# A change to a kernel

A Trainium2 kernel in raw Bass. Each change is traced through the code before it is run; then its result is given, and at the end why.

## The inputs

From the reference program:

~~~python
D_MODEL = 1024
BATCH = 1
SEQ = 1024
DEPTH = 1
HEAD_DIM = 64
NSA_HEADS = 8
NSA_KV_HEADS = 2
NSA_GROUP = NSA_HEADS // NSA_KV_HEADS
CMP_LEN = 32
CMP_STRIDE = 16
CMP_HIDDEN = 256
SEL_BLOCK = 64
SEL_TOPN = 16
NSA_WINDOW = 512
SEL_QBLK = 64
FORCE_SCORE = 1e4
DIL_PAIRS = ((128, 1), (512, 4), (2048, 16))
N_DIL_GROUPS = 3
DIL_HEADS_PER_GROUP = 4
DIL_HEADS = N_DIL_GROUPS * DIL_HEADS_PER_GROUP
QBLK = 128
NUM_BUCKETS = 32
REL_MAX_DIST = 2048
N_BIAS_HEADS = NSA_HEADS + DIL_HEADS
N_EXPERT_GROUPS = 4
EXPERTS_PER_GROUP = 8
N_EXPERTS = N_EXPERT_GROUPS * EXPERTS_PER_GROUP
TOPK_IN_GROUP = 2
D_EXPERT = 512
MOE_ROW_BLOCK = 256
RMS_EPS = 1e-6
NSA_Q_W = NSA_HEADS * HEAD_DIM
NSA_KV_W = 3 * 2 * NSA_KV_HEADS * HEAD_DIM
NSA_GATE_W = 3 * NSA_HEADS
DIL_QKV_W = 3 * DIL_HEADS * HEAD_DIM
MERGE_W = 2 * D_MODEL
IN_W = NSA_Q_W + NSA_KV_W + NSA_GATE_W + DIL_QKV_W + MERGE_W
NSA_OUT_W = NSA_HEADS * HEAD_DIM
DIL_OUT_W = DIL_HEADS_PER_GROUP * HEAD_DIM
def setup_inputs(seed: int = 0) -> dict:
    key = jax.random.key(seed)
    ks = jax.random.split(key, 24)
    def nrm(k, shape, s):
        return jax.random.normal(k, shape, jnp.float32) * s
    return {
        "x": nrm(ks[0], (BATCH, SEQ, D_MODEL), 1.0),
        "c": nrm(ks[1], (BATCH, D_MODEL), 1.0),
        "rel_bias": nrm(ks[2], (NUM_BUCKETS, N_BIAS_HEADS), 0.2),
        "ada_w": nrm(ks[3], (DEPTH, D_MODEL, 6 * D_MODEL), D_MODEL ** -0.5),
        "ada_b": nrm(ks[4], (DEPTH, 6 * D_MODEL), 0.01),
        "norm1": 1.0 + nrm(ks[5], (DEPTH, D_MODEL), 0.02),
        "norm2": 1.0 + nrm(ks[6], (DEPTH, D_MODEL), 0.02),
        "w_in": nrm(ks[7], (DEPTH, D_MODEL, IN_W), D_MODEL ** -0.5),
        "cmp_pos": nrm(ks[8], (DEPTH, 2, CMP_LEN, HEAD_DIM), 0.1),
        "cmp_w1": nrm(ks[9], (DEPTH, 2, CMP_LEN * HEAD_DIM, CMP_HIDDEN), (CMP_LEN * HEAD_DIM) ** -0.5),
        "cmp_w2": nrm(ks[10], (DEPTH, 2, CMP_HIDDEN, HEAD_DIM), CMP_HIDDEN ** -0.5),
        "w_up_nsa": nrm(ks[11], (DEPTH, NSA_OUT_W, D_MODEL), NSA_OUT_W ** -0.5),
        "w_up_dil": nrm(ks[12], (DEPTH, DIL_OUT_W, D_MODEL), DIL_OUT_W ** -0.5),
        "w_o": nrm(ks[13], (DEPTH, D_MODEL, D_MODEL), D_MODEL ** -0.5),
        "router_wg": nrm(ks[14], (DEPTH, D_MODEL, N_EXPERT_GROUPS), D_MODEL ** -0.5),
        "router_bg": nrm(ks[15], (DEPTH, N_EXPERT_GROUPS), 0.01),
        "router_we": nrm(ks[16], (DEPTH, D_MODEL, N_EXPERTS), D_MODEL ** -0.5),
        "router_be": nrm(ks[17], (DEPTH, N_EXPERTS), 0.01),
        "exp_w1": nrm(ks[18], (DEPTH, N_EXPERTS, D_MODEL, D_EXPERT), D_MODEL ** -0.5),
        "exp_w3": nrm(ks[19], (DEPTH, N_EXPERTS, D_MODEL, D_EXPERT), D_MODEL ** -0.5),
        "exp_w2": nrm(ks[20], (DEPTH, N_EXPERTS, D_EXPERT, D_MODEL), D_EXPERT ** -0.5),
        "norm_f": 1.0 + nrm(ks[21], (D_MODEL,), 0.02),
    }
def setup_inputs(seed=0):
    import zlib
    import numpy as np
    out = dict(_drawn_inputs(seed))
    spreads = {}
    factors = {'norm1': 2.962,
     'router_bg': 60.8,
     'router_be': 13.49,
     'norm_f': 7.519,
     'norm2': 2.945,
     'cmp_pos': 3.398}
    for name, (base, spread) in spreads.items():
        noise = np.random.default_rng([zlib.crc32(name.encode()), seed]).standard_normal(out[name].shape)
        drawn = base * np.exp(spread * noise) if base else spread * noise
        out[name] = __import__('jax').numpy.asarray(drawn.astype(out[name].dtype))
    for name, factor in factors.items():
        out[name] = (out[name] * factor).astype(out[name].dtype)
    return out
~~~

## The kernel

This version passes the check below. Parts that the changes do not touch are left out, as marked.

~~~python
from contextlib import ExitStack
import numpy as np
import concourse.bass as bass
from concourse import mybir
ALU = mybir.AluOpType
ACT = mybir.ActivationFunctionType
F32 = mybir.dt.float32
I32 = mybir.dt.int32
U32 = mybir.dt.uint32
AX = mybir.AxisListType.X
P = 128
BANK = 512
D = 1024
KD = D // P
S = 1024
NT = S // P
DH = 64
NSA_H, NSA_KV = 8, 2
DIL_G, DIL_H = 3, 4
# ... lines 20 to 23 left out
CMP_LEN, CMP_STRIDE, CMP_HID = 32, 16, 256
NC = (S - CMP_LEN) // CMP_STRIDE + 1
LP = CMP_LEN // 2
# ... lines 27 to 29 left out
KE = DE // P
# ... lines 31 to 40 left out
C_GATE = C_KV + 6 * P
C_DIL = C_GATE + 3 * NSA_H
DILW = DIL_G * DIL_H * DH
C_MERGE = C_DIL + 3 * DILW
IN_W = C_MERGE + 2 * D
R_Q, R_CK, R_CV, R_SK, R_WK, R_DQ = 0, 512, 640, 768, 896, 1024
# ... lines 47 to 52 left out
BIASW = _at
# ... lines 54 to 60 left out
def shape_constants():
# ... lines 62 to 86 left out
    rows = np.concatenate([
# ... lines 88 to 99 left out
        self.sem, self.n = sem, 0
# ... lines 101 to 106 left out
class Core:
    def __init__(self, nc, ctx, args):
        self.nc, self.ctx, self.stage, self.stage_sems = nc, ctx, ctx, []
# ... lines 110 to 113 left out
        self.psum = ctx.enter_context(nc.psum_tensor("psum", [P, 8, BANK], F32))
# ... lines 115 to 126 left out
        self.d_qk = dram("d_qk", (R_ALL, S))
# ... lines 128 to 130 left out
    def sbuf(self, ctx, name, shape, dt=F32):
        return ctx.enter_context(self.nc.sbuf_tensor("sb_" + name, shape, dt))
    def sem(self, name):
        sem = self.stage.enter_context(self.nc.semaphore(name))
        self.stage_sems.append(sem.num)
        return sem
# ... lines 137 to 151 left out
def settle(eng, passed):
    eng.sem_inc(passed, 1)
ADA_AT = (0, D, BANK, D + BANK)
def stage_condition_and_norm(k, hT, room, oT, hold, vD, ahead):
    nc = k.nc
    with ExitStack() as mem:
        k.stage = mem
# ... lines 159 to 168 left out
        brow = [ahead.b_sel[1][i // 2][:, BANK * (i % 2):BANK * (i % 2 + 1)] for i in range(3)]
        flat = (oT[:, :, :].rearrange("p a b -> p (a b)"), hold.all[:, :],
                vD[:, :, :, :, :].rearrange("p g t h d -> p (g t h d)"))
        whole = [f[:, 0:KD * BANK].rearrange("p (k n) -> p k n", k=KD) for f in flat]
        rest = [flat[i][:, KD * BANK:KD * BANK * 3 // 2].rearrange("p (k n) -> p k n", k=KD // 2) for i in (0, 2)]
# ... lines 174 to 177 left out
        (s_mask, s_vecps, s_vecT, s_cond, s_wide, s_bps, s_brow, s_ss, s_var, s_std, s_rstd, s_xn, s_tr, s_evd, s_eva,
         s_rowps, s_row, s_cols, s_sums, s_modA, s_out) = (k.sem("a_" + n) for n in (
             "mask", "vecps", "vecT", "cond", "cond_wide", "bias_ps", "brow", "ss", "var", "std", "rstd", "xn",
             "transposed", "evac_dve", "evac_act", "mod_row_ps", "mod_row", "mod_cols", "sums", "modA", "modulated"))
        nbias = -(-BIASW // BANK)
        bias_cols = [slice(i * BANK, min(BIASW, (i + 1) * BANK)) for i in range(nbias)]
        by_dve = lambda c: c % 2 == 0
        evacs = [(sum(by_dve(n) for n in range(c + 1)), sum(not by_dve(n) for n in range(c + 1))) for c in range(2 * NT)]
        B_BIAS, B_ROW, B_COL = (2, 3, 0), (1, 2, 3, 1), (0, 2)
        block = k.block(mem)
        def evacuate(copy, c):
            t, half = divmod(c, 2)
            return copy(hT[:, 4 * half:4 * half + 4, t * P:(t + 1) * P],
                        k.psum[:, 4 + c % 4, :].rearrange("p (k c) -> p k c", k=4))
        @block.sync
        def _(sp):
            xv = k.x[0].rearrange("(t p) d -> p t d", p=P)
            ada_w = k.ada_w[0].rearrange("(k p) n -> p k n", p=P)
            for t in range(NT):
                sp.dma_start(xs[:, t, :], xv[:, t, :]).then_inc(s_x[t], 16)
            for i in range(3):
                sp.dma_start(whole[i], ada_w[:, :, ADA_AT[i]:ADA_AT[i] + BANK]).then_inc(s_ada[i], 16)
            for i in range(2):
# ... lines 201 to 207 stand in the diff
            pool.wait_ge(s_mask, 1)
            pool.memset(relb[:, HEADS:], 0.0).then_inc(s_mask, 1)
            for i, cols in enumerate(bias_cols):
                pool.wait_ge(s_brow, (1, 2, 4)[i // 4])
                pool.dma_start(k.d_bias[:, cols], brow[i // 4][G * (i % 4):G * (i % 4) + HEADS, 0:cols.stop - cols.start]
                               ).then_inc(k.s_brow_out, 16)
            pool.wait_ge(k.s_brow_out, 16 * nbias)
        @block.scalar
        def _(act):
            vw = lambda ap: ap.rearrange("a (k p) -> (a k) p", p=P)
            act.dma_start(k.const[:, :], k.c_small).then_inc(s_const, 16)
# ... lines 219 to 234 left out
            def copies(t):
                for c in (2 * t, 2 * t + 1):
                    if not by_dve(c):
                        act.wait_ge(s_tr, c + 1)
                        evacuate(act.copy, c).then_inc(s_eva, 1)
# ... lines 240 to 254 left out
            act.wait_ge(s_eva, evacs[-1][1])
            act.wait_ge(s_evd, evacs[-1][0])
# ... lines 257 to 261 left out
        def _(dve):
# ... lines 263 to 266 left out
            for i in range(4):
# ... lines 268 to 275 left out
                for c in range(4 * i, 4 * i + 4):
                    if by_dve(c):
                        dve.wait_ge(s_tr, c + 1)
                        evacuate(dve.tensor_copy, c).then_inc(s_evd, 1)
# ... lines 280 to 287 left out
            def row(i):
# ... lines 289 to 292 left out
            def modulation(part):
                sh, sc = slice(4 * part, 4 * part + 4), slice(8 + 4 * part, 12 + 4 * part)
                dve.wait_ge(s_cols, 2 * part + 2)
                dve.tensor_tensor(k.mod[:, sh], k.psum[:, B_COL[part], sh], k.vecT[:, 24 + 4 * part:28 + 4 * part], ALU.add
                                  ).then_inc(s_sums, 1)
                dve.tensor_tensor(k.mod[:, sc], k.psum[:, B_COL[part], sc], k.vecT[:, 32 + 4 * part:36 + 4 * part], ALU.add
                                  ).then_inc(s_sums, 1)
                dve.wait_ge(s_sums, 2 * part + 2)
# ... lines 301 to 311 left out
            dve.wait_ge(s_evd, evacs[-1][0])
            dve.wait_ge(s_eva, evacs[-1][1])
# ... lines 314 to 317 left out
        def _(pe):
# ... lines 319 to 321 left out
            def turn(t):
                pe.wait_ge(s_xn, t + 1)
                for c in (2 * t, 2 * t + 1):
                    if c >= 4:
                        pe.wait_ge(s_evd if by_dve(c - 4) else s_eva, evacs[c - 4][0 if by_dve(c - 4) else 1])
# ... lines 327 to 375 left out
RUNS = (
    (C_Q, P, R_Q, 2, SCALE),
    (C_KV, P, R_CK, 1, 1.0),
    (C_KV + 2 * P, 2 * P, R_SK, 1, 1.0),
    (C_DIL, P, R_DQ, 3, SCALE),
    (C_DIL + DILW, P, R_DK, 3, 1.0),
)
RV = 2 * P + 3 * NSA_H
def dilated_tokens(group, slot):
    if group == 0:
        return lambda h: h[:, slot * P:(slot + 1) * P]
    if group == 1:
        r, b = divmod(slot, 2)
        return lambda h: h[:, 512 * b + r:512 * b + r + 509:4]
    return lambda h: h[:, slot:slot + 8 * (P - 1) + 1:8]
def spread_bias(eng, k, s_tab):
    rows = lambda seg, head, start, dims: bass.AP(k.d_bias.tensor, head * BIASW + SEG[seg][0] + start, dims)
    n = 0
    for dst, seg, head, heads, w in ((k.d_sel, "sel", 0, NSA_H, S), (k.d_win, "win", 0, NSA_H, WIN_TILES * P),
                                     (k.d_dtab[0], "d0", 8, DIL_H, 2 * P), (k.d_dtab[1], "d1", 12, DIL_H, 2 * P),
                                     (k.d_dtab[2][:, :, 0:P], "d2", 16, DIL_H, P)):
        eng.dma_start(dst, rows(seg, head, P - 1, [[BIASW, heads], [-1, P], [1, w]])).then_inc(s_tab, 16)
        n += 16
    for h in range(NSA_H):
        eng.dma_start(k.d_cmp[h].rearrange("(a b) v -> b a v", a=8)[:, :, 0:119],
# ... lines 401 to 412 stand in the diff
        graw = ahead.graw
        kT2 = spare[:, 0:4, :].rearrange("p (a h) t -> p a h t", a=2)
        blk = ahead.keys_all[:, 0:2 * LP * NSA_KV * NC].rearrange("p (a l c) -> p a l c", a=2, l=LP)
        act1 = ahead.gelu
# ... lines 417 to 444 stand in the diff
                    sp.dma_start(ahead.keys[DH * x:DH * (x + 1), br, :, :],
                                 k.d_qk[row:row + P, :].rearrange("(h d) t -> d h t", d=DH)).then_inc(ahead.s_keys, 16)
# ... lines 447 to 453 stand in the diff
        @block.gpsimd
# ... lines 455 to 467 stand in the diff
            pool.wait_ge(s_kT, 64)
            for kv in range(2):
                for lp in range(LP):
                    src = kT2[:, kv, :, 2 * lp:2 * lp + CMP_STRIDE * (NC - 1) + 1:CMP_STRIDE]
# ... lines 472 to 533 stand in the diff
                    dve.wait_ge(s_o, 1)
                    for x in range(2):
                        dve.tensor_copy(kc[DH * x:DH * (x + 1), x, :], k.psum[0:DH, 0, 0:NSA_KV * NC]).then_inc(s_out, 1)
                    dve.wait_ge(s_o, 2)
                    dve.tensor_copy(vc[0:NC, :, 0:DH], k.psum[0:NC, 2, 0:NSA_KV * DH].rearrange("p (h d) -> p h d", d=DH)
                                    ).then_inc(s_out, 1)
                if n % 2 == 1:
# ... lines 541 to 579 stand in the diff
                            for lp in range(LP):
                                mm = pe.matmul(k.psum[:, 2 * kv + hc, 0:NSA_KV * NC],
# ... lines 582 to 588 stand in the diff
                                       start=(hc == 0), stop=(hc == 1))
                    mm.then_inc(s_o, 1)
                    pe.wait_ge(s_gelu, 4)
                    for h in range(NSA_KV):
                        for hc in range(2):
                            mm = pe.matmul(k.psum[0:NC, 2, h * DH:(h + 1) * DH], act1[:, 1, hc, h * NC:(h + 1) * NC],
                                           w2c[:, 1, hc, :], start=(hc == 0), stop=(hc == 1))
                    mm.then_inc(s_o, 1)
class Ahead:
    def __init__(self, k, ctx, hold):
        self.keys_all = hold.all[:, 0:2 * NSA_KV * S]
        self.keys = self.keys_all.rearrange("p (b h t) -> p b h t", b=2, h=NSA_KV)
# ... lines 601 to 605 left out
        self.gelu = hold.rest[:, 480:480 + 4 * NSA_KV * NC].rearrange("p (a c n) -> p a c n", a=2, c=2)
        self.graw = hold.rest[:, 1024:1024 + NT * 3 * NSA_H].rearrange("p (t h) -> p t h", t=NT)
        self.wq = [self.b_sel[0][x][:, :].rearrange("p (k c) -> p k c", k=KD) for x in range(2)]
        self.s_wq = [k.sem(f"b_w{i}") for i in range(2)]
# ... lines 610 to 619 left out
class Turns:
    def __init__(self, steps, banks):
        self.banks = banks
        self.chunks, self.engine, self.count = [], [], []
        done = {0: 0, 1: 0}
# ... lines 625 to 640 left out
def stage_nsa(k, vS, gates, kc, vc, o_nsa, q, ahead, turned):
    assert S // 64 <= 16
    nc = k.nc
    with ExitStack() as mem:
        k.stage = mem
# ... lines 646 to 670 left out
        OUT = 7
        before = [sum(2 * len(kinds) for _, _, kinds in steps[:s]) for s in range(NS + 1)]
# ... lines 673 to 691 left out
        def _(pe):
            pe.wait_ge(s_keys, 64)
            for s in range(NS + 2):
# ... lines 695 to 727 left out
                if 0 <= v < NS:
# ... lines 729 to 731 left out
                    for c, part in turns.chunks[v]:
                        pe.wait_ge(s_copied[turns.engine[c]], turns.count[c])
                        for pos, (x, n, j) in enumerate(part):
                            kind = kinds[n]
                            col = (3 * x + kind) * (DH + 1)
# ... lines 737 to 743 left out
        def _(act):
            def copy(c, part):
                n = len(part) * P
                act.wait_ge(s_turned, c + 1)
                if c >= TURNED:
                    act.wait_ge(s_summed, turns.step_of(c - TURNED) + 1)
                act.copy(turned[c % TURNED][:, 0:n], k.psum[:, 4 + c % 3, 0:n]).then_inc(s_cact, 1)
# ... lines 751 to 766 left out
        def _(dve):
            dve.wait_ge(s_clear, 4)
            for s in range(NS + 3):
                v = s - 3
                if 0 <= v and v % 2 == 1:
# ... lines 772 to 774 left out
                    sums = k.psum[:, OUT, 0:6 * (DH + 1)].rearrange("p (a d) -> p a d", d=DH + 1)
                    dve.wait_ge(s_summed, v + 1)
                    dve.tensor_scalar(den, sums[:, :, DH], 0.5, None, ALU.max).then_inc(s_small, 1)
# ... lines 778 to 788 left out
                if s < NS:
# ... lines 790 to 792 left out
                    for x in range(2):
                        for n, kind in enumerate(kinds):
# ... lines 795 to 799 left out
                            src = k.psum[:, 2 * x:2 * x + 2, :].rearrange("p a b -> p (a b)")[:, off:off + w]
# ... lines 801 to 821 left out
def stage_dilated(k, vD, spare, turned, hold):
    nc = k.nc
    with ExitStack() as mem:
        k.stage = mem
        sb = lambda n, s, d=F32: k.sbuf(mem, "e_" + n, s, d)
        SETS = DIL_G * DIL_H // 2
# ... lines 828 to 831 left out
        stage = [sb(f"stage{n}", [P, NT, 2, DH + 2]) for n in range(SETS)]
        probs = [[sb(f"probs{i}{x}", [P, BANK]) for x in range(2)] for i in range(3)]
        s_in = [k.sem(f"e_in{n}") for n in range(SETS)]
        (s_passed, s_scores, s_biased, s_probs, s_turned, s_cact, s_cdve, s_summed, s_staged, s_store) = (
            k.sem("e_" + n) for n in ("passed", "scores", "biased", "probs", "turned", "copied_act", "copied_dve",
                                      "summed", "staged", "store"))
# ... lines 838 to 864 left out
        def _(sp):
            def load(n):
                i, g = sets[n]
                r = DIL_H * DH * g + P * i
                sp.dma_start(q[n][:, :], k.d_qk[R_DQ + r:R_DQ + r + P, :]).then_inc(s_in[n], 16)
                sp.dma_start(keys[n][:, :], k.d_qk[R_DK + r:R_DK + r + P, :]).then_inc(s_in[n], 16)
# ... lines 871 to 878 left out
            for n, (i, g) in enumerate(sets):
# ... lines 880 to 884 left out
                rows = k.d_dil[g, :, 2 * i:2 * i + 2, :]
# ... lines 886 to 898 left out
        def _(pe):
            for s in range(NS + 2):
# ... lines 901 to 913 left out
                if 0 <= v < NS:
                    for c, part in turns.chunks[v]:
# ... lines 916 to 919 left out
                        for pos, (x, m, j) in enumerate(part):
                            col = (2 * m + j) * P
# ... lines 922 to 925 left out
                if 0 <= v < NS:
# ... lines 927 to 930 left out
                    for c, part in turns.chunks[v]:
                        pe.wait_ge(s_copied[turns.engine[c]], turns.count[c])
                        for pos, (x, m, j) in enumerate(part):
                            col = (2 * m + x) * (DH + 1)
# ... lines 935 to 941 left out
        def _(act):
            def copy(c, part):
                w = len(part) * P
                act.wait_ge(s_turned, c + 1)
                if c >= TURNED:
                    act.wait_ge(s_summed, turns.step_of(c - TURNED) + 1)
                act.copy(turned[c % TURNED][:, 0:w], k.psum[:, 4 + c % 2, 0:w]).then_inc(s_cact, 1)
# ... lines 949 to 993 left out
class Hold:
# ... lines 995 to 1003 left out
        self.s_w = [k.sem(f"g_w{i}") for i in range(2)]
        self.s_u = [k.sem(f"g_u{i}") for i in range(2)]
    def load_gates(self, eng, k, c):
        w_in = k.w_in[0].rearrange("(k p) n -> p k n", p=P)
        for g in range(2):
            col = C_MERGE + g * D + c * P
# ... lines 1010 to 1015 left out
def stage_merge(k, hT, oT, o_nsa, sg, mT, g1row, g2row, w_o, hold, s_wo):
    nc = k.nc
    with ExitStack() as mem:
        k.stage = mem
        sb = lambda n, s, d=F32: k.sbuf(mem, "g_" + n, s, d)
        HB = BANK // 2
# ... lines 1022 to 1031 left out
        s_dl, s_v, s_ew, s_sum, s_tr, s_eva, s_evd = (k.sem("g_" + n) for n in (
# ... lines 1033 to 1067 left out
        def _(dve):
# ... lines 1069 to 1097 left out
            def products(u):
# ... lines 1099 to 1101 left out
                for kk in range(KD):
                    if kk:
                        dve.wait_ge(s_acc, KD * u + kk)
                    col = k.cond[:, kk:kk + 1]
                    (dve.scalar_tensor_tensor(acc[u % 4][:, :], ada[:, kk, :], col, acc[u % 4][:, :], ALU.mult, ALU.add)
                     if kk else dve.tensor_scalar(acc[u % 4][:, :], ada[:, 0, :], col, None, ALU.mult)).then_inc(s_acc, 1)
            def modulation(u):
                g, part_ = divmod(u, 4)
                dve.wait_ge(s_modps, u + 1)
                if g in (0, 3):
                    if u == 0:
                        dve.wait_ge(s_gb, 32)
                    dst = (g2row if g else g1row)[:, part_ * HB:(part_ + 1) * HB]
# ... lines 1115 to 1219 left out
def stage_out(k, mT, g1row, w_o, x2, logits, s_wo, room):
    nc = k.nc
    with ExitStack() as mem:
        k.stage = mem
# ... lines 1224 to 1236 left out
        s_store = [k.sem(f"h_store{i}") for i in range(2)]
# ... lines 1238 to 1332 left out
        def _(act):
            for t in range(NT + 1):
                if t < NT:
                    col = slice(t, t + 1)
# ... lines 1337 to 1342 left out
                if t >= 1:
# ... lines 1344 to 1347 left out
                    for kk in range(4, KD):
                        act.activation(h2T[u % 2][:, kk, :], k.psum[:, 5, (kk - 4) * P:(kk - 3) * P], ACT.Identity,
                                       scale=k.modA[:, 1, kk:kk + 1], bias=k.mod[:, 24 + kk:25 + kk]).then_inc(s_ha, 1)
NBIG, CAPB, CAPS = 12, P, P // 2
# ... lines 1352 to 1354 left out
RING = 10
# ... lines 1356 to 1360 left out
def stage_moe(k, rows, logits, g2row):
    nc = k.nc
    with ExitStack() as mem:
        k.stage = mem
# ... lines 1365 to 1370 left out
        hT = sb("hT", [P, KE, P])
# ... lines 1372 to 1404 left out
        both = scratch(NT + 1, NE)
# ... lines 1406 to 1411 left out
        late, moved, base = scratch(NT, NE), scratch(NT, NE), scratch(NT, NE)
        pick = scratch(2, NT, NE)
        dest, quot, unit, row = (scratch(2, NT) for _ in range(4))
# ... lines 1415 to 1418 left out
        (s_v, s_exp, s_dv, s_hot, s_rank, s_onehots, s_slots, s_idx, s_be, s_nf) = (k.sem("m_" + n) for n in (
            "dve", "exp", "dexp", "onehots", "rank_ps", "slot_onehots", "slots_ps", "slots", "blocks", "norm_f"))
        s_w = [k.sem(f"m_w{i}") for i in range(RING)]
        s_g = [k.sem(f"m_gathered{i}") for i in range(2)]
        s_st, s_zeroed = k.sem("m_summed"), k.sem("m_zeroed")
        (s_turned, s_xT, s_gu, s_silu, s_hid, s_y, s_ys, s_g2) = (k.sem("m_" + n) for n in (
            "turned", "xT", "gate_up", "silu", "hidden", "y", "ys", "g2half"))
# ... lines 1426 to 1483 left out
        def _(pool):
            halves = k.d_xn.rearrange("s (h d) -> (s h) d", h=2)
            sums = k.d_sum.rearrange("s (h d) -> (s h) d", h=2)
# ... lines 1487 to 1490 left out
            def add(b):
                r = order[b]
                pool.wait_ge(s_ys, b + 1)
                if b >= 1:
                    pool.wait_ge(s_st, 16 * b)
                settle(pool, s_passed)
                if isbig[b]:
                    pool.indirect_dma_start(k.d_sum, bass.IndirectOffsetOnAxis(ap=idx_big[:, r:r + 1], axis=0),
                                            ys[b % 2][:, :], None, bounds_check=S - 1, oob_is_err=False, compute_op=ALU.add
                                            ).then_inc(s_st, 16)
                else:
                    pool.indirect_dma_start(sums, bass.IndirectOffsetOnAxis(ap=idx_small[:, r - NBIG:r - NBIG + 1], axis=0),
                                            ys[b % 2][:, 0:BANK], None, bounds_check=2 * (S - 1 + 1) - 1, oob_is_err=False,
                                            compute_op=ALU.add).then_inc(s_st, 16)
# ... lines 1505 to 1548 left out
        def _(act):
# ... lines 1550 to 1553 left out
            def modulate(dst, w, done):
                for kk in range(KD):
                    src = (k.psum[:, 2 + kk // 4, (kk % 4) * P:(kk % 4 + 1) * P] if w == CAPB else
# ... lines 1557 to 1592 left out
        def _(dve):
# ... lines 1594 to 1598 left out
            v.inc(tt(dl, lg, gmax.unsqueeze(2).to_broadcast([P, NT, NG]), ALU.subtract)); v.wait(dve)
# ... lines 1600 to 1615 left out
            tt(dv, top[:, :, 1], top[:, :, 0], ALU.subtract).then_inc(s_dv, 1)
# ... lines 1617 to 1634 left out
            v.inc(stt(key, cnt, float(NE), const(K_E32, NE), ALU.mult, ALU.subtract)); v.wait(dve)
# ... lines 1636 to 1656 left out
            v.inc(tt(delta, ostart, off, ALU.subtract)); v.wait(dve)
            v.inc(tt(delta, delta, spill, ALU.add))
            v.inc(tt(late, prior, spill.unsqueeze(1).to_broadcast([P, NT, NE]), ALU.add)); v.wait(dve)
            v.inc(ts(late, late, 0.0, None, ALU.is_ge))
            v.inc(tt(base, prior, off.unsqueeze(1).to_broadcast([P, NT, NE]), ALU.add)); v.wait(dve)
            v.inc(tt(moved, late, delta.unsqueeze(1).to_broadcast([P, NT, NE]), ALU.mult)); v.wait(dve)
# ... lines 1663 to 1669 left out
            v.inc(ts(unit, unit, ROUND, None, ALU.subtract)); v.wait(dve)
# ... lines 1671 to 1685 left out
            pairs = lambda src, half, lo, hi: src[halves[half], lo:hi].rearrange("p (b two) -> p b two", two=2)[:, :, half]
# ... lines 1687 to 1705 left out
            for half in range(2):
                part = slice(CAPS * half, CAPS * (half + 1))
                dve.tensor_copy(g2half[part, :], g2row[part, BANK * half:BANK * (half + 1)]).then_inc(s_g2, 1)
            dve.wait_ge(s_g2, 2)
            for b in range(NE):
                for half in range(2):
# ... lines 1712 to 1715 left out
                    tt(hT[:, 2 * half:2 * half + 2, 0:width[b]], up, sg[half][:, :, 0:width[b]], ALU.mult
                       ).then_inc(s_hid, 1)
# ... lines 1718 to 1727 left out
            dve.sem_inc(s_oys, 1)
            dve.wait_ge(s_st, 16 * NE)
            n = extra(dve)
            with dve.If(n > 0):
                with dve.Fori(0, NOVER) as i:
                    with dve.If(i < n):
                        for half in range(2):
                            dve.wait_ge(s_osilu, 2 * i + (half + 1))
                            up = k.psum[:, half, :].rearrange("p (c g n) -> p c g n", c=2, g=2)[:, :, 1, :]
                            tt(hT[:, 2 * half:2 * half + 2, :], up, sg[half][:, :, :], ALU.mult).then_inc(s_ohid, 1)
# ... lines 1738 to 1743 left out
            for t in range(NT + 1):
# ... lines 1745 to 1747 left out
                if t >= 1:
                    u, col = t - 1, slice(t - 1, t)
                    dve.wait_ge(s_std, u + 1)
                    dve.reciprocal(rstd[:, col], std[:, col]).then_inc(s_rstd, 1)
                    dve.wait_ge(s_rstd, u + 1)
                    stt(ya[u], ya[u], rstd[:, col], nf, ALU.mult, ALU.mult).then_inc(s_fin, 1)
        @block.tensor
        def _(pe):
# ... lines 1756 to 1769 left out
            def turn(src, w, done):
# ... lines 1771 to 1773 left out
                tr.then_inc(done, 1)
            def gate_up(c, w, x, views):
                for which in range(2):
                    col = (2 * (c % 2) + which) * w
# ... lines 1778 to 1797 left out
            for b in range(NE):
                views = [gate_w(slot_of(b, 0)), gate_w(slot_of(b, 1))]
                pe.wait_ge(s_xT, b + 1)
                pe.wait_ge(s_w[slot_of(b, 0)], loads(b, 0))
                pe.wait_ge(s_w[slot_of(b, 1)], loads(b, 1))
                for c in range(KE):
                    if c % 2 == 0 and b >= 1:
                        pe.wait_ge(s_hid, 2 * (b - 1) + c // 2 + 1)
# ... lines 1806 to 1814 left out
                pe.wait_ge(s_w[slot_of(b, 2)], loads(b, 2))
                for c in range(KE):
                    if c % 2 == 0:
                        pe.wait_ge(s_hid, 2 * b + c // 2 + 1)
                    mm = down(c, width[b], 4 + 2 * (b % 2), down_w(slot_of(b, 2)))
                mm.then_inc(s_y, 1)
            pe.sem_inc(s_oy, 1)
            pe.sem_inc(s_ot, 1)
            pe.wait_ge(s_ys, NE)
            n = extra(pe)
            with pe.If(n > 0):
                with pe.Fori(0, NOVER) as i:
# ... lines 1827 to 1839 left out
def build(nc, args):
    with ExitStack() as ctx:
        k = Core(nc, ctx, args)
        s_wo = k.sem("w_o")
        k.s_kT, k.s_brow_out = k.sem("cmp_rows"), k.sem("bias_rows")
        k.stage_sems.clear()
        rows = k.sbuf(ctx, "rows", [P, KD, S])
        logits = k.sbuf(ctx, "logits", [P, NT, NG + NE])
        g2row = k.sbuf(ctx, "g2row", [P, D])
        with ExitStack() as mix:
# ... lines 1850 to 1857 stand in the diff
            with ExitStack() as kv:
                vD = k.sbuf(kv, "vD", [P, DIL_G, NT, DIL_H, DH + 1])
                with ExitStack() as nsa:
                    vS = k.sbuf(nsa, "vS", [P, NT, 4, DH + 1])
                    gates = k.sbuf(nsa, "gates", [P, NT, 3 * NSA_H])
                    kc = k.sbuf(nsa, "kc", [P, 2, NSA_KV * NC])
                    vc = k.sbuf(nsa, "vc", [P, NSA_KV, DH + 1])
# ... lines 1865 to 1871 stand in the diff
            g1row = k.sbuf(mix, "g1row", [P, D])
            w_o = k.sbuf(mix, "w_o_sb", [P, KD, D])
            stage_merge(k, rows, oT, o_nsa, sg, mT, g1row, g2row, w_o, hold, s_wo)
            stage_out(k, mT, g1row, w_o, rows, logits, s_wo, room)
        stage_moe(k, rows, logits, g2row)
def kernel(**inputs):
    import numpy as _np
    import concourse.bacc as _bacc
    from concourse import mybir as _mybir
    from concourse.bass_utils import run_bass_kernel_spmd as _run
# ... lines 1882 to 1885 left out
    for name, value in given.items():
        a = _np.ascontiguousarray(value)
        arrays[f"in_{name}_dram"] = a
        args[name] = nc.dram_tensor(f"in_{name}_dram", a.shape, _mybir.dt.from_np(a.dtype), kind="ExternalInput").ap()
# ... lines 1890 to 1893 left out
~~~

## The check

Each version is built for the chip and then run in the instruction-level simulator with its race detector on. The run must end, and the outputs must be finite and agree with the reference within bounds. A version can fail by a data race, a semaphore race, a deadlock, NaN or inf, wrong values, a read of memory that it has not written, or a refusal by the build. The simulator fills memory that was never written with NaN and refuses most reads of bytes that still belong to an earlier tile. The race detector takes semaphore waits and drains, with what follows from them, as order. Queue order serves between TensorE's matmuls and transposes, except in the row-tile case below; on another engine it does not order a compute instruction's write after an earlier compute instruction's read, whatever the distance. It also counts as data races, when nothing orders them, two engines on one PSUM bank and 32-partition quadrant, reads included; two matmuls from different row tiles of one tiling mode into one bank and quadrant; and two Pool instructions in which different Q7 cores both read or both write the same 16 partitions, the cores being counted from each operand's start partition. A wait on an engine's compute instruction covers its earlier compute instructions. Most reads of SBUF or PSUM bytes last written under another tensor's name are refused, padding included.

## Change 1, to the kernel above

~~~diff
--- before.py
+++ after.py
@@ -201,7 +201,7 @@
                 sp.dma_start(rest[i], ada_w[:, 4 * i:4 * i + 4, ADA_AT[3]:ADA_AT[3] + BANK]).then_inc(s_ada[3 + i], 16)
             w_in = k.w_in[0].rearrange("(k p) n -> p k n", p=P)
             for s in range(2):
-                sp.dma_start(ahead.wq[s], w_in[:, :, P * s:P * (s + 1)]).then_inc(ahead.s_wq[s], 16)
+                sp.dma_start(ahead.wq[s], w_in[:, :, P * s:P * (s + 1)]).then_inc(ahead.s_wq[0], 16)
         @block.gpsimd
         def _(pool):
             pool.memset(relb[BUCKETS:BUCKETS + 1, 0:HEADS], MASKED).then_inc(s_mask, 1)
@@ -401,12 +401,22 @@
                       rows("cmp", h, 7, [[126, 16], [-1, 8], [1, 119]])).then_inc(s_tab, 16)
         n += 16
     return n
-def stage_projections(k, hT, vS, vD, gates, w1c, w2c, kc, vc, spare, ahead):
+def stage_projections(k, hT, vS, vD, gates, room, kc, vc, spare, ahead):
     nc = k.nc
     with ExitStack() as mem:
         k.stage = mem
         sb = lambda n, s, d=F32: k.sbuf(mem, "b_" + n, s, d)
-        wq, s_w = ahead.wq, ahead.s_wq
+        late = room[:, 0:2 * KD * P].rearrange("p (s k c) -> p s k c", s=2, k=KD)
+        wq, s_w = [ahead.wq, [late[:, s] for s in range(2)]], ahead.s_wq
+        sums = room[:, 2 * KD * P:6 * KD * P].rearrange("p (b i k c) -> p b i k c", b=2, i=4, k=KD // 2)
+        m1, u2, u5, u3 = (room[:, 6 * KD * P + i * BANK:6 * KD * P + (i + 1) * BANK] for i in range(4))
+        w1c = room[:, 0:2 * LP * CMP_HID].rearrange("p (a l n) -> p a l n", a=2, l=LP)
+        w2c = room[:, 2 * LP * CMP_HID:].rearrange("p (a c d) -> p a c d", a=2, c=2)
+        half_k = KD // 2 * BANK
+        vflat = vD[:, :, :, :, :].rearrange("p g t h d -> p (g t h d)")
+        tok = [vflat[:, i * half_k:(i + 1) * half_k].rearrange("p (k t) -> p k t", k=KD // 2) for i in range(3)] + [
+            spare[:, 4:6, :].rearrange("p a t -> p (a t)").rearrange("p (k t) -> p k t", k=KD // 2)]
+        quarter = lambda a, b: hT[:, a * KD // 2:(a + 1) * KD // 2, b * BANK:(b + 1) * BANK]
         stage = [ahead.b_sel[1][x][:, :].rearrange("p (a b) -> p a b", a=2) for x in range(2)]
         wva = ahead.b_win_all[:, 0:KD * RV].rearrange("p (k c) -> p k c", k=KD)
         wvd = sb("wvd", [P, DIL_G, KD, 256])
@@ -417,28 +427,37 @@
         s_store = [k.sem(f"b_store{i}") for i in range(2)]
         s_tab, s_ones, s_cw = k.sem("b_tables"), k.sem("b_ones"), k.sem("b_cmp_weights")
         s_wv = [k.sem(f"b_wv{i}") for i in range(4)]
-        s_h0, s_h1, s_eva, s_evd, s_v, s_va, s_vd = (k.sem("b_" + n) for n in (
-            "half0_ps", "half1_ps", "half0_out", "half1_out", "v_ps", "v_act", "v_dve"))
+        s_tok, s_sums, s_done, s_v, s_va, s_vd = (k.sem("b_" + n) for n in (
+            "token_sums", "weight_sums", "products", "v_ps", "v_act", "v_dve"))
+        s_m1, s_used = k.sem("b_m1_out"), k.sem("b_products_used")
         s_kT = k.s_kT
         s_zero, s_blk, s_hid, s_gelu, s_o, s_out, s_table = (k.sem("b_cmp_" + n) for n in (
             "zero", "blocks", "hidden", "gelu", "out_ps", "out", "tables"))
         w_in = k.w_in[0].rearrange("(k p) n -> p k n", p=P)
-        pairs_before = [sum(r[3] for r in RUNS[:i]) for i in range(len(RUNS))]
-        npairs = sum(r[3] for r in RUNS)
+        pairs = [(col + 2 * P * i, col + 2 * P * i + gap, row + 2 * P * i, scale)
+                 for col, gap, row, n, scale in RUNS for i in range(n)]
+        npairs = len(pairs)
+        CMP_PAIR = [p[2] for p in pairs].index(R_CK)
+        M1, M6, M5, M7, M2, M3, M4 = range(7)
+        done = lambda g, i: 7 * g + i + 1
+        bank = lambda g, i: (7 * g + i) % 8
+        U2, U5, C22, U3, C11, C12, C21 = range(7)
+        used = lambda g, i: 7 * g + i + 1
+        last_use = {M6: U2, M5: U5, M7: U3, M2: C11, M3: C12, M4: C21}
         vjobs = [(s, t) for s in range(4) for t in range(NT)]
-        OUT_AT = 6
+        CMP_AT, OUT_AT = 9, 14
         block = k.block(mem)
         @block.sync
         def _(sp):
-            for run, (col, gap, row, n, scale) in enumerate(RUNS):
-                with sp.Fori(0 if run else 1, n) as i:
-                    g = i + pairs_before[run]
-                    for s in range(2):
-                        sp.wait_ge(s_h1, 2 * g + (s + 1))
-                        sp.dma_start(wq[s], w_in[:, :, bass.ds(i * (2 * P) + (col + gap * s), P)]
-                                     ).then_inc(s_w[s], 16)
+            for g, (col, col2, row, scale) in enumerate(pairs):
+                if g == 0:
+                    continue
+                if g >= 2:
+                    sp.wait_ge(s_done, done(g - 2, M4))
+                for s, c in enumerate((col, col2)):
+                    sp.dma_start(wq[g % 2][s], w_in[:, :, c:c + P]).then_inc(s_w[g % 2], 16)
             for s in range(2):
-                sp.wait_ge(s_store[s], 16 * (npairs + 1))
+                sp.wait_ge(s_store[s], 16 * npairs)
             sp.wait_ge(s_hid, 4)
             for br, row in ((0, R_SK), (1, R_WK)):
                 for x in range(2):
@@ -447,7 +466,6 @@
             for i in range(NSA_H // 2):
                 sp.dma_start(spare[:, i, :], k.d_qk[R_Q + P * i:R_Q + P * (i + 1), :]).then_inc(ahead.s_q[i], 16)
             sp.wait_ge(s_table, 1)
-            sp.wait_ge(s_h1, 2 * npairs + 2)
             sp.wait_ge(s_v, NT)
             ahead.load_bias(sp, k, 0)
             sp.wait_ge(s_out, 3)
@@ -455,13 +473,12 @@
         def _(pool):
             tables = spread_bias(pool, k, s_tab)
             pool.memset(vS[:, :, :, DH:DH + 1], 1.0).then_inc(s_ones, 1)
-            pool.memset(vD[:, :, :, :, DH:DH + 1], 1.0).then_inc(s_ones, 1)
             pool.memset(kc[:, :, :], 0.0).then_inc(s_zero, 1)
             pool.memset(vc[:, :, :], 0.0).then_inc(s_zero, 1)
             pool.wait_ge(s_zero, 2)
             pool.memset(vc[0:NC, :, DH:DH + 1], 1.0).then_inc(s_zero, 1)
             for kv in range(2):
-                pool.wait_ge(s_store[kv], 16 * (pairs_before[1] + 2))
+                pool.wait_ge(s_store[kv], 16 * (CMP_PAIR + 1))
                 src = k.d_qk[R_CK + P * kv:R_CK + P * (kv + 1), :].rearrange("(h d) t -> d h t", d=DH)
                 pool.dma_start(kT2[0:DH, kv], src).then_inc(s_kT, 16)
                 pool.dma_start(kT2[DH:P, kv, :, 0:S - 1], src[:, :, 1:S]).then_inc(s_kT, 16)
@@ -472,62 +489,98 @@
                     dst = blk[:, kv, lp, :].rearrange("p (h c) -> p h c", h=NSA_KV)
                     col = 72 + LP * kv + lp
                     pool.tensor_scalar(dst, src, k.vecT[:, col:col + 1], None, ALU.add).then_inc(s_blk, 1)
+            pool.wait_ge(s_done, done(npairs - 1, M7))
+            pool.memset(vD[:, :, :, :, DH:DH + 1], 1.0).then_inc(s_ones, 1)
             pool.wait_ge(s_ones, 2)
             pool.wait_ge(s_tab, tables)
             pool.sem_inc(s_table, 1)
         @block.scalar
         def _(act):
-            act.sem_inc(s_eva, 2)
-            for s in range(2):
-                act.sem_inc(s_store[s], 16)
-            for run, (col, gap, row, n, scale) in enumerate(RUNS):
-                if run == 1:
+            for g, (col, col2, row, scale) in enumerate(pairs):
+                act.wait_ge(s_done, done(g, M1))
+                if g >= 1:
+                    act.wait_ge(s_used, used(g - 1, C11))
+                act.activation(m1, k.psum[:, bank(g, M1), :], ACT.Copy, scale=scale).then_inc(s_m1, 1)
+                if g == CMP_PAIR:
                     act.dma_start(wva[:, :, 0:P], w_in[:, :, C_SELV:C_SELV + P]).then_inc(s_wv[0], 16)
                     act.dma_start(wva[:, :, P:RV], w_in[:, :, C_WINV:C_GATE + 3 * NSA_H]).then_inc(s_wv[0], 16)
-                    for g in range(DIL_G):
-                        c0 = C_DIL + 2 * DILW + 256 * g
-                        act.dma_start(wvd[:, g], w_in[:, :, c0:c0 + 256]).then_inc(s_wv[g + 1], 16)
-                if run == 3:
-                    for kv in range(2):
-                        act.dma_start(w1c[:, kv], k.cmp_w1[0, kv].rearrange("(l p) n -> p l n", p=P)).then_inc(s_cw, 16)
-                        act.dma_start(w2c[:, kv], k.cmp_w2[0, kv].rearrange("(c p) n -> p c n", p=P)).then_inc(s_cw, 16)
-                with act.Fori(0, n) as i:
-                    g = i + pairs_before[run]
-                    for s in range(2):
-                        act.wait_ge(s_h0, 2 * g + (s + 1))
-                        act.wait_ge(s_store[s], 16 * g + 16)
-                        act.activation(stage[s][:, 0, :], k.psum[:, 2 * s, :], ACT.Copy, scale=scale
-                                       ).then_inc(s_eva, 1)
-                        act.wait_ge(s_eva, 2 * g + (s + 3))
-                        act.wait_ge(s_evd, 2 * g + (s + 3))
-                        act.dma_start(k.d_qk[bass.ds(i * (2 * P) + (row + P * s), P), :],
-                                      stage[s].rearrange("p a b -> p (a b)")).then_inc(s_store[s], 16)
+                    for n in range(DIL_G):
+                        c0 = C_DIL + 2 * DILW + 256 * n
+                        act.dma_start(wvd[:, n], w_in[:, :, c0:c0 + 256]).then_inc(s_wv[n + 1], 16)
+                act.wait_ge(s_used, used(g, C12))
+                act.dma_start(k.d_qk[row:row + P, :], stage[0].rearrange("p a b -> p (a b)")).then_inc(s_store[0], 16)
+                act.wait_ge(s_used, used(g, C21))
+                act.dma_start(k.d_qk[row + P:row + 2 * P, :], stage[1].rearrange("p a b -> p (a b)")
+                              ).then_inc(s_store[1], 16)
+            act.wait_ge(s_done, done(npairs - 1, M4))
             for kv in range(2):
-                for hc in range(2):
-                    act.wait_ge(s_hid, 2 * kv + hc + 1)
-                    act.activation(act1[:, kv, hc, :], k.psum[:, 2 * kv + hc, 0:NSA_KV * NC], ACT.Gelu_apprx_tanh
-                                   ).then_inc(s_gelu, 1)
+                act.dma_start(w1c[:, kv], k.cmp_w1[0, kv].rearrange("(l p) n -> p l n", p=P)).then_inc(s_cw, 16)
+                act.dma_start(w2c[:, kv], k.cmp_w2[0, kv].rearrange("(c p) n -> p c n", p=P)).then_inc(s_cw, 16)
             for n, (s, t) in enumerate(vjobs):
                 if n % 2 == 0:
                     act.wait_ge(s_v, n + 1)
                     dst = vS[:, t, :, 0:DH] if s == 0 else vD[:, s - 1, t, :, 0:DH]
                     if s == 0:
-                        act.copy(graw[:, t, :], k.psum[:, 4 + n % 4, 256:RV])
-                    act.copy(dst, k.psum[:, 4 + n % 4, 0:256].rearrange("p (h d) -> p h d", d=DH)).then_inc(s_va, 1)
+                        act.copy(graw[:, t, :], k.psum[:, 4 + (n + 2) % 4, 256:RV])
+                    act.copy(dst, k.psum[:, 4 + (n + 2) % 4, 0:256].rearrange("p (h d) -> p h d", d=DH)).then_inc(s_va, 1)
+                if n == CMP_AT:
+                    for kv in range(2):
+                        for hc in range(2):
+                            act.wait_ge(s_hid, 2 * kv + hc + 1)
+                            act.activation(act1[:, kv, hc, :], k.psum[:, 2 * kv + hc, 0:NSA_KV * NC], ACT.Gelu_apprx_tanh
+                                           ).then_inc(s_gelu, 1)
             act.wait_ge(s_va, len(vjobs) // 2)
             act.wait_ge(s_vd, len(vjobs) // 2)
             act.activation(gates[:, :, :], graw[:, :, :], ACT.Sigmoid).then_inc(s_va, 1)
         @block.vector
         def _(dve):
-            dve.sem_inc(s_evd, 2)
-            for run, (col, gap, row, n, scale) in enumerate(RUNS):
-                with dve.Fori(0, n) as i:
-                    g = i + pairs_before[run]
-                    for s in range(2):
-                        dve.wait_ge(s_h1, 2 * g + (s + 3))
-                        dve.wait_ge(s_store[s], 16 * g + 16)
-                        dve.tensor_scalar(stage[s][:, 1, :], k.psum[:, 2 * s + 1, :], scale, None, ALU.mult
-                                          ).then_inc(s_evd, 1)
+            def weight_sums(g):
+                dve.wait_ge(s_w[g % 2], 32 * (g // 2 + 1))
+                if g >= 2:
+                    dve.wait_ge(s_done, done(g - 2, M3))
+                a11, a12, a21, a22 = (wq[g % 2][s][:, 4 * h:4 * h + 4, :] for s in range(2) for h in range(2))
+                s1, s2, s3, s4 = (sums[:, g % 2, i] for i in range(4))
+                dve.tensor_tensor(s1, a21, a22, ALU.add).then_inc(s_sums, 1)
+                dve.wait_ge(s_sums, 4 * g + 1)
+                dve.tensor_tensor(s2, s1, a11, ALU.subtract).then_inc(s_sums, 1)
+                dve.tensor_tensor(s3, a11, a21, ALU.subtract).then_inc(s_sums, 1)
+                dve.wait_ge(s_sums, 4 * g + 2)
+                dve.tensor_tensor(s4, a12, s2, ALU.subtract).then_inc(s_sums, 1)
+            weight_sums(0)
+            dve.tensor_tensor(tok[0], quarter(0, 1), quarter(0, 0), ALU.subtract).then_inc(s_tok, 1)
+            dve.wait_ge(s_tok, 1)
+            dve.tensor_tensor(tok[1], quarter(1, 1), tok[0], ALU.subtract).then_inc(s_tok, 1)
+            dve.tensor_tensor(tok[2], quarter(1, 1), quarter(0, 1), ALU.subtract).then_inc(s_tok, 1)
+            dve.wait_ge(s_tok, 2)
+            dve.tensor_tensor(tok[3], quarter(1, 0), tok[1], ALU.subtract).then_inc(s_tok, 1)
+            for g, (col, col2, row, scale) in enumerate(pairs):
+                add = lambda dst, i, src: dve.scalar_tensor_tensor(dst, k.psum[:, bank(g, i), :], scale, src,
+                                                                   ALU.mult, ALU.add).then_inc(s_used, 1)
+                dve.wait_ge(s_m1, g + 1)
+                dve.wait_ge(s_done, done(g, M6))
+                if g >= 1:
+                    dve.wait_ge(s_used, used(g - 1, C21))
+                add(u2, M6, m1)
+                dve.wait_ge(s_used, used(g, U2))
+                dve.wait_ge(s_done, done(g, M5))
+                add(u5, M5, u2)
+                dve.wait_ge(s_used, used(g, U5))
+                dve.wait_ge(s_done, done(g, M7))
+                if g >= 1:
+                    dve.wait_ge(s_store[1], 16 * g)
+                add(stage[1][:, 1, :], M7, u5)
+                add(u3, M7, u2)
+                dve.wait_ge(s_done, done(g, M2))
+                if g >= 1:
+                    dve.wait_ge(s_store[0], 16 * g)
+                add(stage[0][:, 0, :], M2, m1)
+                if g + 1 < npairs:
+                    weight_sums(g + 1)
+                dve.wait_ge(s_done, done(g, M3))
+                add(stage[0][:, 1, :], M3, u5)
+                dve.wait_ge(s_used, used(g, U3))
+                dve.wait_ge(s_done, done(g, M4))
+                add(stage[1][:, 0, :], M4, u3)
             for n, (s, t) in enumerate(vjobs):
                 if n == OUT_AT:
                     dve.wait_ge(s_zero, 3)
@@ -541,39 +594,49 @@
                     dve.wait_ge(s_v, n + 1)
                     dst = vS[:, t, :, 0:DH] if s == 0 else vD[:, s - 1, t, :, 0:DH]
                     if s == 0:
-                        dve.tensor_copy(graw[:, t, :], k.psum[:, 4 + n % 4, 256:RV])
-                    dve.tensor_copy(dst, k.psum[:, 4 + n % 4, 0:256].rearrange("p (h d) -> p h d", d=DH)
+                        dve.tensor_copy(graw[:, t, :], k.psum[:, 4 + (n + 2) % 4, 256:RV])
+                    dve.tensor_copy(dst, k.psum[:, 4 + (n + 2) % 4, 0:256].rearrange("p (h d) -> p h d", d=DH)
                                     ).then_inc(s_vd, 1)
         @block.tensor
         def _(pe):
-            pe.sem_inc(s_h1, 2)
-            for run, (col, gap, row, n, scale) in enumerate(RUNS):
-                with pe.Fori(0, n) as i:
-                    g = i + pairs_before[run]
-                    for s in range(2):
-                        pe.wait_ge(s_w[s], 16 * g + 16)
-                        for half in range(2):
-                            pe.wait_ge(s_evd if half else s_eva, 2 * g + (s + 1))
-                            for kk in range(KD):
-                                mm = pe.matmul(k.psum[:, 2 * s + half, :], wq[s][:, kk, :],
-                                               hT[:, kk, half * BANK:(half + 1) * BANK],
-                                               start=(kk == 0), stop=(kk == KD - 1))
-                            mm.then_inc(s_h1 if half else s_h0, 1)
+            def product(g, i, w, x):
+                n = 7 * g + i
+                if n >= 8:
+                    was, j = divmod(n - 8, 7)
+                    pe.wait_ge(s_m1 if j == M1 else s_used, was + 1 if j == M1 else used(was, last_use[j]))
+                for kk in range(KD // 2):
+                    mm = pe.matmul(k.psum[:, bank(g, i), :], w[:, kk, :], x[:, kk, :], start=(kk == 0), stop=(kk == KD // 2 - 1))
+                mm.then_inc(s_done, 1)
+            for g in range(npairs):
+                a11, a12, a21, a22 = (wq[g % 2][s][:, 4 * h:4 * h + 4, :] for s in range(2) for h in range(2))
+                s1, s2, s3, s4 = (sums[:, g % 2, i] for i in range(4))
+                pe.wait_ge(s_w[g % 2], 32 * (g // 2 + 1))
+                product(g, M1, a11, quarter(0, 0))
+                pe.wait_ge(s_sums, 4 * g + 4)
+                pe.wait_ge(s_tok, 2)
+                product(g, M6, s2, tok[1])
+                product(g, M5, s1, tok[0])
+                pe.wait_ge(s_tok, 3)
+                product(g, M7, s3, tok[2])
+                product(g, M2, a12, quarter(1, 0))
+                product(g, M3, s4, quarter(1, 1))
+                pe.wait_ge(s_tok, 4)
+                product(g, M4, a22, tok[3])
             for n, (s, t) in enumerate(vjobs):
                 if t == 0:
                     pe.wait_ge(s_wv[s], 32 if s == 0 else 16)
+                if n == 2:
+                    pe.wait_ge(s_used, used(npairs - 1, C21))
                 if n >= 4:
                     pe.wait_ge(s_vd if n % 2 else s_va, (n - 4) // 2 + 1)
                 tokens = dilated_tokens(max(s - 1, 0), t)
                 for kk in range(KD):
                     rhs = wva[:, kk, :] if s == 0 else wvd[:, s - 1, kk, :]
-                    mm = pe.matmul(k.psum[:, 4 + n % 4, 0:rhs.shape[-1]], tokens(hT[:, kk, :]), rhs,
+                    mm = pe.matmul(k.psum[:, 4 + (n + 2) % 4, 0:rhs.shape[-1]], tokens(hT[:, kk, :]), rhs,
                                    start=(kk == 0), stop=(kk == KD - 1))
                 mm.then_inc(s_v, 1)
-                if n == 1:
+                if n == CMP_AT:
                     pe.wait_ge(s_cw, 64)
-                    pe.wait_ge(s_eva, 2 * npairs + 2)
-                    pe.wait_ge(s_evd, 2 * npairs + 2)
                     for kv in range(2):
                         pe.wait_ge(s_blk, LP * (kv + 1))
                         for hc in range(2):
@@ -582,7 +645,7 @@
                                                w1c[:, kv, lp, hc * P:(hc + 1) * P], blk[:, kv, lp, :],
                                                start=(lp == 0), stop=(lp == LP - 1))
                             mm.then_inc(s_hid, 1)
-                if n == 3:
+                if n == CMP_AT + 2:
                     pe.wait_ge(s_gelu, 2)
                     for hc in range(2):
                         mm = pe.matmul(k.psum[0:DH, 0, 0:NSA_KV * NC], w2c[:, 0, hc, :], act1[:, 0, hc, :],
@@ -1850,8 +1913,6 @@
             oT = k.sbuf(mix, "oT", [P, 6, S])
             hold = Hold(k, mix)
             room = k.sbuf(mix, "room", [P, 2 * LP * CMP_HID + 4 * DH])
-            w1c = room[:, 0:2 * LP * CMP_HID].rearrange("p (a l n) -> p a l n", a=2, l=LP)
-            w2c = room[:, 2 * LP * CMP_HID:].rearrange("p (a c d) -> p a c d", a=2, c=2)
             o_nsa = room[:, 0:NT * NSA_H * DH].rearrange("p (t c) -> p t c", t=NT)
             turned = [room[:, (NT + i) * BANK:(NT + i + 1) * BANK] for i in range(TURNED)]
             sg = [room[:, (NT + 2 * i) * BANK:(NT + 2 * i + 2) * BANK].rearrange("p (g t) -> p g t", g=2) for i in range(4)]
@@ -1865,7 +1926,7 @@
                     ahead = Ahead(k, nsa, hold)
                     k.stage_sems.clear()
                     stage_condition_and_norm(k, rows, room, oT, hold, vD, ahead)
-                    stage_projections(k, rows, vS, vD, gates, w1c, w2c, kc, vc, oT, ahead)
+                    stage_projections(k, rows, vS, vD, gates, room, kc, vc, oT, ahead)
                     stage_nsa(k, vS, gates, kc, vc, o_nsa, oT, ahead, turned)
                 stage_dilated(k, vD, oT, turned, hold)
             mT = k.sbuf(mix, "mT", [P, KD, S])
~~~

### Trace

1. The hunks in order.
   - Norm stage: both first weight loads now increment `ahead.s_wq[0]`.
   - Signature and views: `room` is carved into `late`, `sums`, `m1/u2/u5/u3`, `w1c` and `w2c`. `tok[0..2]` lie in `vD`, and `tok[3]` lies in `spare[:, 4:6]`.
   - Names: `s_tok, s_sums, s_done, s_m1, s_used` replace `s_h0, s_h1, s_eva, s_evd`. `pairs`, `done`, `bank`, `used`, `last_use`, `CMP_AT` are new, and `OUT_AT` goes from 6 to 14.
   - Sync: weight loads per pair, `s_store` counts without the initial 16, and the `s_h1` wait removed.
   - Pool: the ones column of `vD` moves later, and the `s_store` threshold changes.
   - Scalar: the `m1` copy, stores and compression weights at the end of the pairs, and V banks rotated to `4 + (n + 2) % 4`.
   - Vector: weight sums, token sums, seven adds per pair.
   - Tensor: seven products per pair over eight banks, a wait at `n == 2`, compression at n=9 and n=11.
   - `build`: `w1c`/`w2c` views removed and `room` passed.

2. Is the seven-product algebra right? s1=a21+a22, s2=s1-a11, s3=a11-a21, s4=a12-s2. tok0=B12-B11, tok1=B22-tok0, tok2=B22-B12, tok3=B21-tok1. With u2=M1+M6 and u5=u2+M5, C22=u5+M7, C12=u5+M3, C11=M1+M2. C21=u2+M7+M4 carries a plus sign because tok3 is already negated. `scale` multiplies every product exactly once. The values are correct.

3. Sizes. `room` holds 2·16·256+256 = 8448 columns. `late` takes 0:2048, `sums` 2048:6144, the four temporaries 6144:8192. `vD` holds 3·8·4·65 = 6240 columns and the three `tok` views need 6144. `tok[3]` needs 2048 and gets 2·1024. All fit, and each view stays under its own tensor's name.

4. Weight counts. Pair 0 waits `s_w[0]` at 32, which the two norm-stage loads of 16 give. Pair 1 waits `s_w[1]` at 32, pair 2 `s_w[0]` at 64, pair 9 `s_w[1]` at 160. Could the load for pair 2 overwrite weights still being read? Sync waits `done(0, M4)`=7. PE reached it through `s_sums` 4, so the Vector reads are before it too. Ordered, and the increments to one semaphore never overlap an unfinished earlier pair.

5. `sums` for pair g+1 is rewritten after `done(g - 1, M3)`, and M4 reads only `a22`, so no reader of `sums` remains. Inside, s2 waits 4g+1 and s4 waits 4g+2, which is the increment of s2. The Trainium skill, on VectorE, says the pipeline drain does not make a same-engine read-after-write safe; these waits supply that order.

6. Temporaries. `m1` for pair g waits `used(g - 1, C11)`, its last reader. u2 waits `used(g - 1, C21)`, which covers all old reads of u2, u5 and u3. C22 waits `s_store[1]` 16g and C11 waits `s_store[0]` 16g, so `stage` is free. Stores wait C12 and C21. These hold for g=0, 5 and 9.

7. Can the pairs deadlock? Product (g, i) needs consumption of number 7g+i-8. For (1, M6), number 8, that is M1 of pair 0, signalled by `s_m1`. Vector in pair g asks for weights g+1, which need only `done(g - 1, M4)`. Scalar waits C21(g), which needs M4(g), which needs C12(g-1). Each chain points backwards, so it makes progress.

8. Banks within the pairs. The issue order M1, M6, M5, M7, M2, M3, M4 is 0..6, matching `done`. `last_use` gives M7 its second reader U3. From number 8 on, each bank's reader is awaited by the product that reuses it. The pair part is clean.

9. The hand-over to the V jobs. `RUNS` gives 2+1+1+3+3 = 10 pairs, so products are numbers 0..69. Pair 9 uses 63..69, banks 7,0,1,2,3,4,5. Bank 6 was last written by number 62, M4 of pair 8, read by Vector in C21(8), `used` value 63. Bank 7 was last written by number 63, M1 of pair 9, read by Scalar in `act.activation(m1, ...)`, `s_m1` value 10.

10. V job 0 writes bank `4 + (0 + 2) % 4` = 6, and job 1 writes bank 7. What does PE wait for before them? Only `pe.wait_ge(s_wv[s], 32 ...)`, whose loads Scalar issues in pair 2. `if n == 2: pe.wait_ge(s_used, used(npairs - 1, C21))` comes after both jobs, and `n >= 4` later still.

11. Do the product waits of pair 9 cover these readers? Numbers 63..69 wait on consumers of 55..61: C21(7), `s_m1` 9, then U2, U5, U3, C11, C12 of pair 8. The highest `s_used` value is used(8, C12)=62 and the highest `s_m1` is 9. Neither 63 nor 10 is reached.

12. Could another path carry the order? `s_sums` 40 comes from `weight_sums(9)`, run in pair 8 between C11 and C12, so before C21(8). `s_w[1]` 160 hangs on `done(7, M4)`. `s_tok` is from the beginning. None depends on C21(8) or on Scalar's copy of M1(9). Scalar's copy may even be delayed by its preceding wait on used(8, C21) and the store issue. PE's job 0 and job 1 writes are therefore unordered with those reads, all on the same bank and on every quadrant. The skill's PSUM page says that such an overlap of two engines is a collision which the hardware does not arbitrate.

13. Remaining places. Compression at n=9 uses banks 0..3, after the n=2 wait. `w1c` loads follow used(9, C21) and done(9, M4), so every use of `room` is over. The `vD` ones column waits done(9, M7)=67, after the last PE reads of tok0..2, and Vector's reads of them are before that. The removed `s_h1` wait before `load_bias` is covered by `s_hid` 4, issued after every product. `s_store` 48 for pair 2 matches three stores. Gelu at n=9 on Scalar needs `s_hid`, signalled after job 9, while PE's n=11 waits `s_gelu` 2; no cycle.

14. Weighing: numbers, sizes and waits are sound up to the hand-over. There, the first two V jobs overwrite banks 6 and 7 with no wait on C21 of pair 8 or on Scalar's M1 copy of pair 9. The missing order holds on every schedule, so the race detector is expected to report a data race on PSUM, first at job 0 on bank 6 against Vector's read.

Verdict before the run: it fails with a data race (chance of passing: 4 in 100).

### Result

The version failed with a data race.

~~~text
PsumBankConflict: PSUM bank conflict (core 0): PE WRITE(psum) and the earlier DVE READ(psum) both use PSUM bank 6, partitions 0-31, and nothing orders them: the earlier instruction is DVE instruction #150 and engine PE is only synchronized with DVE instructions through #149.
Prior Instruction I-946 : DVE TensorScalarPtr wait:S[b_products]>=63 out=[dt.float32@sb_n_b_sel11_set:[[1024, 128], [1, 512]]] in=[dt.float32@psum_set+3072:[[4096, 128], [1, 512]], 1, dt.float32@sb_room_set+7680:[[8448, 128], [1, 512]]] op0=AluOpType.mult reverse0=False op1=AluOpType.add reverse1=False apply_transpose=False is_tensor_scalar_addr=False is_scalar_tensor_tensor=True is_tensor_tensor_scan=False negate_second_output=False  update:S[b_products_used]++1
Current Instruction I-1404 :  PE Matmult wait:S[b_wv0]>=32 out=[dt.float32@psum_set+3072:[[4096, 128], [1, 280]]] in=[dt.float32@sb_n_b_win_set:[[2560, 128], [1, 280]], dt.float32@sb_rows_set:[[8192, 128], [1, 128]]] start_tensor_calc=True stop_tensor_calc=False tile_size=(128, 128) tile_position=(0, 0) 
~~~

## Trying a fix

Steps 9 to 12 found it: PE I-1404 is V job 0 on bank 6, and DVE #150 (I-946, waiting `s_used` 63 as C21) reads pair 9's M1? No: pair 8's M4 is bank 6's last product. Job 0 needs `s_used` 63, job 1 `s_m1` 10.

~~~diff
--- before.py
+++ after.py
@@ -626,4 +626,8 @@
                 if t == 0:
                     pe.wait_ge(s_wv[s], 32 if s == 0 else 16)
+                if n == 0:
+                    pe.wait_ge(s_used, used(npairs - 2, C21))
+                if n == 1:
+                    pe.wait_ge(s_m1, npairs)
                 if n == 2:
                     pe.wait_ge(s_used, used(npairs - 1, C21))
~~~

Job 0 now follows C21 of pair 8 and job 1 follows Scalar's M1 copy of pair 9; the kept wait at `n == 2` covers banks 0 to 5. Neither consumer depends on a V job, so no deadlock arises, and later increments of both semaphores come from the same engine in order. The remaining risk is a second fault, hidden so far, in the compression or hand-over code that the stopped run never reached. Chance of passing: 88 in 100.

The patched version passed the check.

The run confirms that order at banks 6 and 7 suffices for this check; it does not test the two waits apart, and the patched version was not run on a chip. The patch cures the fault, gives up only PE's unordered start of jobs 0 and 1, and leaves no other place to mend in the printed lines. In the cause, "reads pair 9's M1? No" is a false start and "waiting `s_used` 63" is wrong: I-946 waits `s_done` 63 and raises `s_used` to 63. In the forecast, `s_m1` has no "later increments": 10 is its last.

## Why change 1 failed

The deciding rule, that two engines on one PSUM bank and quadrant need an order, stands in the check. Before the change the projections used banks 0 to 3 only and the V jobs banks 4 to 7, so jobs 0 and 1 needed no wait on them. The Trainium skill's PSUM page says that such an overlap raises an error and that readers mostly get wrong data. Values computed on a chip could be wrong when Vector lags; late enough, job 0 would overwrite pair 8's M4 unread.

The trace in hindsight. The verdict was right, with the right cause. Steps 9 to 12 decided it, and they hold: pair 9's product waits reach `s_used` 62 and `s_m1` 9, one short of each reader, and no other path carries the order. The message confirms the bank 6 pair. The bank 7 gap was not reported; the patched version closes it with `pe.wait_ge(s_m1, npairs)`, a line that no run tested alone. The pass also agrees with steps 2 to 8 and 13 on the algebra, the buffers and the semaphore counts. No deciding step rested on left-out lines.

To carry over. When a phase with its own bank rotation follows a ring of PSUM banks, list for each of its first writes the bank's last product and every reader of it on another engine, and check that the waits before the write, directly or through other waits, order it after those readers. A wait placed a few jobs later does not cover the first ones.
